# A change to a kernel

A Trainium2 kernel in raw Bass. Each change is traced through the code before it is run; then its result is given, and at the end why.

## The inputs

From the reference program:

~~~python
D_MODEL = 1024
BATCH = 1
SEQ = 2048
DEPTH = 2
GRID_W = 64
CTX_LEN = 256
N_MIXERS = 2
N_A = (DEPTH + 1) // 2
N_B = DEPTH // 2
N_HEADS = 8
NOPE_DIM = 128
ROPE_DIM = 64
V_DIM = 128
Q_LORA = 384
KV_LORA = 256
ATTN_W = N_HEADS * V_DIM
MLA_IN = Q_LORA + KV_LORA + ROPE_DIM + ATTN_W
ROPE_BASE = 10000.0
Q_BLOCK = 128
CONV_W = D_MODEL
CONV_K = 31
CONV_PAD = CONV_K // 2
EPS = 1e-6
kernel_name = "hybrid_mla_conformer_prefix_dit"
_drawn_inputs = setup_inputs
def setup_inputs(seed: int = 0) -> dict:
    key = jax.random.key(seed)
    ks = iter(jax.random.split(key, 32))
    f32 = jnp.float32
    def nrm(shape, scale):
        return jax.random.normal(next(ks), shape, f32) * scale
    d = D_MODEL
    return {
        "x": nrm((BATCH, SEQ, d), 1.0),
        "c": nrm((BATCH, d), 1.0),
        "ctx": nrm((BATCH, CTX_LEN, d), 1.0),
        "c_ctx": nrm((d,), 1.0),
        "w_mod": nrm((DEPTH, d, 3 * d), 0.3 * d ** -0.5),
        "b_mod": nrm((DEPTH, 3 * d), 0.01),
        "g_pre": 1.0 + nrm((DEPTH, d), 0.02),
        "g_post": 1.0 + nrm((DEPTH, d), 0.02),
        "mla_w_in": nrm((N_A, d, MLA_IN), d ** -0.5),
        "mla_g_q": 1.0 + nrm((N_A, Q_LORA), 0.02),
        "mla_w_uq": nrm((N_A, Q_LORA, N_HEADS * (NOPE_DIM + ROPE_DIM)), Q_LORA ** -0.5),
        "mla_g_kv": 1.0 + nrm((N_A, KV_LORA), 0.02),
        "mla_w_ukv": nrm((N_A, KV_LORA, N_HEADS * (NOPE_DIM + V_DIM)), KV_LORA ** -0.5),
        "mla_w_o": nrm((N_A, ATTN_W, d), ATTN_W ** -0.5),
        "cv_w_in": nrm((N_B, d, 3 * CONV_W), d ** -0.5),
        "cv_w_dw": nrm((N_B, CONV_K, 1, CONV_W), CONV_K ** -0.5),
        "cv_b_dw": nrm((N_B, CONV_W), 0.01),
        "cv_g_ln": 1.0 + nrm((N_B, CONV_W), 0.02),
        "cv_b_ln": nrm((N_B, CONV_W), 0.01),
        "cv_w_o": nrm((N_B, CONV_W, d), CONV_W ** -0.5),
    }
def setup_inputs(seed=0):
    import zlib
    import numpy as np
    out = dict(_drawn_inputs(seed))
    spreads = {}
    factors = {'ctx': 5.01,
     'c_ctx': 3.106,
     'b_mod': 3.262,
     'g_pre': 8.0,
     'g_post': 8.0,
     'mla_g_q': 8.0,
     'mla_g_kv': 8.0,
     'cv_b_dw': 46.778,
     'cv_g_ln': 35.909,
     'cv_b_ln': 64.0}
    for name, (base, spread) in spreads.items():
        noise = np.random.default_rng([zlib.crc32(name.encode()), seed]).standard_normal(out[name].shape)
        drawn = base * np.exp(spread * noise) if base else spread * noise
        out[name] = __import__('jax').numpy.asarray(drawn.astype(out[name].dtype))
    for name, factor in factors.items():
        out[name] = (out[name] * factor).astype(out[name].dtype)
    return out
~~~

## The kernel

This version passes the check below. Parts that the changes do not touch are left out, as marked.

~~~python
from contextlib import ExitStack
import numpy as np
import concourse.bass as bass
from concourse import mybir
F32 = mybir.dt.float32
F32R = mybir.dt.float32r
ALU = mybir.AluOpType
ACT = mybir.ActivationFunctionType
AXX = mybir.AxisListType.X
P = 128
D = 1024
KD = D // P
SEQ, CTX = 2048, 256
TOK = SEQ + CTX
BLK = 512
NBLK = SEQ // BLK
HEADS, NOPE, ROPE, VDIM = 8, 128, 64, 128
QL, KVL = 384, 256
KQ, KKV = QL // P, KVL // P
CONV_K, PAD = 31, 15
PHASES = 8
CCH = P // PHASES
NCOL = SEQ // PHASES
# ... lines 24 to 30 left out
MOD_FIRST = 2 * KD
# ... lines 32 to 36 left out
    def __init__(self, eng, sem, base=0):
        self.eng, self.sem, self.base, self.n = eng, sem, base, 0
# ... lines 39 to 45 left out
    def sem(self, name):
        return self.nc.alloc_semaphore(name=name)
    def sems(self, name, n):
        return [self.sem(f"{name}{i}") for i in range(n)]
def root_mean(nc, net, out, sums, n):
    return nc.scalar.activation(out, sums, ACT.Sqrt, scale=1.0 / n, bias=net.eps[:])
def split3(nc, out, whi, wlo, xhi, xlo, first, last):
    nc.tensor.matmul(out, whi, xhi, start=first, stop=False)
    nc.tensor.matmul(out, whi, xlo, start=False, stop=False)
    return nc.tensor.matmul(out, wlo, xhi, start=False, stop=last)
def scale_rows(nc, net, l, streams):
    scale = 3 * KD * l + KD
# ... lines 58 to 67 left out
def front(nc, net):
    R = BLK // P
    MR = 7
    hid = [(net.x, b * BLK, R, 0) for b in range(NBLK)] + [(net.ctx, 0, CTX // P, 1)]
    first_tile = [sum(t for _, _, t, _ in hid[:b]) for b in range(len(hid) + 1)]
# ... lines 73 to 100 left out
    with nc.cleanup_on_exit(), ExitStack() as st:
        sb = lambda n, s, d=F32: st.enter_context(nc.sbuf_tensor("fr_" + n, s, d))
        hhi, hlo = sb("hhi", [P, 2, KD, BLK], F32R), sb("hlo", [P, 2, KD, BLK], F32R)
        xt = sb("x", [P, R, D])
        tmp = sb("tmp", [P, 2, BLK])
        wst = sb("w", [P, 2, D])
        whi, wlo = sb("whi", [P, 3, D], F32R), sb("wlo", [P, 3, D], F32R)
        lat = sb("lat", [P, MR * D])
        raw = lat[:, 0:6 * BLK].rearrange("p (m n) -> p m n", m=6)
        xn = lat[:, 6 * BLK:11 * BLK].rearrange("p (m n) -> p m n", m=5)
# ... lines 111 to 113 left out
        rs = sb("rs", [P, 2, BLK])
# ... lines 115 to 118 left out
        ob, rob = sb("ob", [P, 4, BLK]), sb("rob", [P, 2, BLK])
        junk = tmp.rearrange("p a n -> p (a n)")
# ... lines 121 to 123 left out
        sx, rx = sb("sx", [P, R]), sb("rx", [P, R])
        gq, gkv = sb("gq", [P, KQ]), sb("gkv", [P, KKV])
        ps = st.enter_context(nc.psum_tensor("fr_ps", [P, 4, BLK], F32))
        T = st.enter_context(nc.psum_tensor("fr_T", [P, 2, BLK], F32))
        SUM = st.enter_context(nc.psum_tensor("fr_sum", [P, 2, BLK], F32))
        s_mw, s_w, s_x = net.sems("fr_mod_in", MR), net.sems("fr_w_in", 2), net.sems("fr_x_in", R)
        s_st, s_rst = net.sems("fr_stored", 4), net.sems("fr_rstored", 2)
# ... lines 131 to 136 left out
        mod, amul, cc = net.mod, net.amul, net.cc
        block = st.enter_context(nc.Block())
# ... lines 139 to 155 left out
            def load_x(b):
                src, row, tiles, _ = hid[b]
                for r in range(tiles):
                    sp.dma_start(xt[:, r], src[row + r * P:row + (r + 1) * P, :]).then_inc(s_x[r], 16)
            def load_w(g):
                name = seq[g][1]
                c = CHUNKS.index(name if name[0] != "C" else "R" + name[1])
                n = width_of(name)
                sp.dma_start(wst[:, g % 2, 0:n], net.w_front[c, :, 0:n]).then_inc(s_w[g % 2], 16)
# ... lines 165 to 222 left out
            def transposes(b, k):
                _, _, tiles, _ = hid[b]
                n = b * KD + k
                if k == 0:
                    pe.wait_ge(s_xv, sum((hid[x][2] + 1) // 2 for x in range(b + 1)))
                    pe.wait_ge(s_xg, sum(hid[x][2] // 2 for x in range(b + 1)))
                if n >= 2:
                    pe.wait_ge(s_h, n - 1)
                for r in range(tiles):
                    mm = nc.tensor.transpose(T[:, n % 2, r * P:(r + 1) * P], xt[:, r, k * P:(k + 1) * P], net.ident[:])
                mm.then_inc(s_T, 1)
# ... lines 234 to 292 left out
            def statistics(b, first=0, last=R):
                for r in range(first, min(last, hid[b][2])):
                    act.wait_ge(s_x[r], 16 * sum(r < h[2] for h in hid[:b + 1]))
                    if b or r:
                        act.wait_ge(s_ss, first_tile[b] + r)
                        act.wait_ge(s_hlo, b * KD)
                    nc.scalar.activation(junk[:], xt[:, r], ACT.Square, accum_out=sx[:, r:r + 1]).then_inc(s_ss, 1)
# ... lines 300 to 306 left out
            def w_high(g):
                n = width_of(seq[g][1])
                act.wait_ge(s_w[g % 2], 16 * (g // 2 + 1))
                if g >= 3:
                    act.wait_ge(s_out, first_out[g - 2])
                nc.scalar.activation(whi[:, g % 3, 0:n], wst[:, g % 2, 0:n], ACT.Copy).then_inc(s_whi, 1)
            def modulated(b, k):
                _, _, tiles, s = hid[b]
                n = b * KD + k
                act.wait_ge(s_T, n + 1)
                if n >= 2:
                    act.wait_ge(s_hlo, n - 1)
                nc.scalar.activation(tmp[:, n % 2, 0:tiles * P], T[:, n % 2, 0:tiles * P], ACT.Identity,
                                     scale=amul[:, 0, k, s:s + 1], bias=mod[:, k, s:s + 1]).then_inc(s_h, 1)
# ... lines 321 to 417 left out
        def normalise(eng, r):
            return eng.tensor_scalar(xt[:, r], xt[:, r], rx[:, r:r + 1], None, ALU.mult)
        @block.vector
        def _(dve):
            def inverse(b):
                dve.wait_ge(s_rt, b + 1)
                r = rx[:, 0:hid[b][2]]
                nc.vector.reciprocal(r, r).then_inc(s_rx, 1)
                dve.wait_ge(s_rx, b + 1)
                for r in range(0, hid[b][2], 2):
                    normalise(nc.vector, r).then_inc(s_xv, 1)
            def w_low(g):
                n = width_of(seq[g][1])
                dve.wait_ge(s_whi, g + 1)
                nc.vector.tensor_tensor(wlo[:, g % 3, 0:n], wst[:, g % 2, 0:n], whi[:, g % 3, 0:n].bitcast(F32),
                                        ALU.subtract).then_inc(s_wlo, 1)
# ... lines 434 to 488 left out
            for i in range(MOD_FIRST):
# ... lines 490 to 492 left out
                for s in range(2):
                    if i:
                        dve.wait_ge(s_mdot, 2 * i + s - 1)
                    nc.vector.scalar_tensor_tensor(out=mjunk[:, s], in0=mwst[:, i % MR], scalar=1.0, in1=cb[:, s],
                                                   op0=ALU.mult, op1=ALU.mult,
                                                   accum_out=msum[:, i, s:s + 1]).then_inc(s_mdot, 1)
# ... lines 499 to 508 left out
            for g, (t, name) in enumerate(seq):
# ... lines 510 to 549 left out
                for o, (kind, i, e, w, ctx) in enumerate(outs[g], first_out[g]):
                    if by_dve[o]:
                        dve.wait_ge(s_out, o + 1)
                        rotate(roped[o] + t + 1, ps[:, o % 4], s_evd)
        @block.gpsimd
        def _(pool):
            for b, (_, _, tiles, _) in enumerate(hid):
# ... lines 557 to 671 stand in the diff
    slots = list(range(NKT // 2)) + ["den"] + list(range(NKT // 2, NKT))
    cuts = [0, 5, 10, 14, SLOTS]
    TAIL = 2
    KEARLY = 2
    with nc.cleanup_on_exit(), ExitStack() as st:
        sb = lambda n, s, d=F32: st.enter_context(nc.sbuf_tensor("at_" + n, s, d))
# ... lines 678 to 697 left out
        og = sb("og", [P, 2, BLK])
        wmod = sb("wmod", [P, 2, KD, P])
        gp = sb("gp", [P, 2 * KD])
        gpT = sb("gpT", [2 * KD, P])
        S = st.enter_context(nc.psum_tensor("at_S", [P, NCHUNK, BLK], F32))
        T = st.enter_context(nc.psum_tensor("at_T", [P, 2, BLK], F32))
# ... lines 704 to 712 left out
        s_mused, s_mprod, s_mstep, s_mod, s_amul, s_gp, s_gpT, s_row, s_rowst = (
# ... lines 714 to 720 left out
        block = st.enter_context(nc.Block())
# ... lines 722 to 1128 left out
        def _(pool):
# ... lines 1130 to 1146 left out
            def diagonal_low(h, j, i):
# ... lines 1148 to 1151 left out
                nc.gpsimd.tensor_tensor(dgx[:], net.ident[:], rl[:, i % 2:i % 2 + 1].to_broadcast([P, P]),
                                        ALU.mult).then_inc(s_dgx, 1)
                pool.wait_ge(s_dgx, t + 1)
                nc.gpsimd.tensor_tensor(dglo[:, j % 2, i * P:(i + 1) * P], dgx[:],
                                        dghi[:, j % 2, i * P:(i + 1) * P].bitcast(F32), ALU.subtract).then_inc(s_dg, 1)
# ... lines 1157 to 1170 left out
            with pool.Fori(1, HEADS - 1) as h:
                for j in range(NBH):
                    phase(h, j)
            for j in range(NBH):
# ... lines 1175 to 1303 stand in the diff
    with nc.cleanup_on_exit(), ExitStack() as st:
        sb = lambda n, s, d=F32: st.enter_context(nc.sbuf_tensor("ci_" + n, s, d))
        wst = sb("w", [P, 3, D])
        whi, wlo = sb("whi", [P, 3, D], F32R), sb("wlo", [P, 3, D], F32R)
        sig = sb("sig", [P, 2, BLK])
        ub, gb = sb("ub", [P, 2, PHASES, BLK // PHASES]), sb("gb", [P, 2, PHASES, BLK // PHASES])
        raw = sb("raw", [P, 4, NCOL])
# ... lines 1311 to 1318 left out
        ps = st.enter_context(nc.psum_tensor("ci_ps", [P, 8, BLK], F32))
        s_w = net.sems("ci_w_in", 3)
        s_ust, s_gst, s_zst = net.sems("ci_u_stored", 2), net.sems("ci_g_stored", 2), net.sems("ci_z_stored", 2)
        s_raw = net.sems("ci_raw_in", 4)
        (s_const, s_pad, s_taps, s_whi, s_wlo, s_ab, s_g, s_sig, s_mul, s_thi, s_tlo, s_uhi, s_ulo, s_bhi, s_blo, s_cv,
# ... lines 1324 to 1331 stand in the diff
        TAIL = ("G0", "G1", 0, 1, 2, "G2", 3, 4, 5, "G3", 6, 7)
        def loop(eng, body):
            body(0, True, False)
            body(1, False, False)
            with eng.Fori(2, GROUPS - 1) as g:
                body(g, False, False)
            body(GROUPS - 1, False, True)
        def load_w(sp, g, s):
            sp.dma_start(wst[:, s], net.cv_w_in[bass.ds(g * 3 + s, 1)].rearrange("a p n -> p (a n)")
                         ).then_inc(s_w[s], 16)
        def columns(dram, g, b):
            return dram[bass.ds(g, 1), :, :, b * (BLK // PHASES):(b + 1) * (BLK // PHASES)].rearrange(
                "a c s n -> c (a s) n")
        def load_u(sp, g, q):
            sp.dma_start(raw[:, q % 4], net.u_chunks[bass.ds(g * CH + q, 1)].rearrange("a p n -> p (a n)")
# ... lines 1347 to 1356 stand in the diff
            def store_gate(g, b):
                sp.wait_ge(s_mul, g * 8 + (NBLK + b + 1))
                sp.dma_start(columns(net.gate1, g, b), gb[:, b % 2]).then_inc(s_gst[b % 2], 16)
# ... lines 1360 to 1367 left out
            def body(g, first, last):
                if not first:
                    sp.wait_ge(s_tlo, g)
                sp.dma_start(taps[:], net.taps[bass.ds(g, 1)].rearrange("a p q t -> p (a q) t")).then_inc(s_taps, 16)
                for n in range(CH):
# ... lines 1373 to 1376 left out
                    if not last and n < 3:
                        sp.wait_ge(s_wlo, g * 3 + (n + 1))
# ... lines 1379 to 1401 left out
        def w_high(act, g, s, first):
            act.wait_ge(s_w[s], g * 16 + 16)
            if not first:
                if s == G:
                    act.wait_ge(s_g, g * NBLK)
                else:
                    act.wait_ge(s_ab, g * 2 * NBLK)
# ... lines 1409 to 1416 stand in the diff
                nc.scalar.activation(sig[:, n % 2], src, ACT.Sigmoid).then_inc(s_sig, 1)
            def u_high(g, q):
                act.wait_ge(s_raw[q % 4], g * 32 + 16 * (q // 4 + 1))
                if not isinstance(g, int) or g or q >= 2:
                    act.wait_ge(s_cv, g * CH + (q - 1))
                nc.scalar.activation(uhi[:, q % 2, HALO:HALO + NCOL], raw[:, q % 4], ACT.Copy).then_inc(s_uhi, 1)
            def evict_z(g, q):
# ... lines 1424 to 1427 left out
                nc.scalar.activation(zb[:, q % 2], ps[:, 6 + q % 2, 0:NCOL], ACT.Identity,
                                     bias=bdw[:, bass.ds(g * CH + q, 1)]).then_inc(s_z, 1)
                if not (isinstance(g, int) and g == 0 and q == 0):
                    square(g * CH + (q - 1))
            def square(n):
                act.wait_ge(s_zs, n + 1)
                nc.scalar.activation(d[:], d[:], ACT.Square).then_inc(s_dsq, 1)
# ... lines 1435 to 1437 left out
            def body(g, first, last):
# ... lines 1439 to 1480 left out
        def _(dve):
# ... lines 1482 to 1485 left out
            def w_low(g, s):
                dve.wait_ge(s_whi, g * 3 + (s + 1))
                nc.vector.tensor_tensor(wlo[:, s], wst[:, s], whi[:, s].bitcast(F32), ALU.subtract).then_inc(s_wlo, 1)
# ... lines 1489 to 1521 left out
            def body(g, first, last):
# ... lines 1523 to 1546 left out
                nc.vector.tensor_tensor(tlo[:], taps[:], thi[:].bitcast(F32), ALU.subtract).then_inc(s_tlo, 1)
# ... lines 1548 to 1550 left out
                else:
# ... lines 1552 to 1554 left out
                    for x in TAIL[1:]:
                        if isinstance(x, int):
                            if x + 2 < CH:
                                band_and_low(g, x + 2)
# ... lines 1559 to 1566 stand in the diff
        def _(pe):
# ... lines 1568 to 1573 stand in the diff
            def convolve(g, q):
                pe.wait_ge(s_ulo, g * CH + (q + 1))
# ... lines 1576 to 1579 left out
                for j in range(OFFS):
                    w = [t[:, q % 2, j].rearrange("p c f -> p (c f)") for t in (bhi, blo)]
                    mm = split3(nc, ps[:, 6 + q % 2, 0:NCOL], w[0], w[1], uhi[:, q % 2, j:j + NCOL],
                                ulo[:, q % 2, j:j + NCOL], j == 0, j == OFFS - 1)
                mm.then_inc(s_cv, 1)
            def gate(g, b):
# ... lines 1586 to 1590 left out
                product(g, G, n % 6, b).then_inc(s_g, 1)
            def body(g, first, last):
                for b in range(NBLK):
                    for s in (B, A):
                        n = 2 * b + s
                        if b == 0:
                            pe.wait_ge(s_wlo, g * 3 + (s + 1))
# ... lines 1598 to 1622 left out
        def _(pool):
            def bands(g):
                pool.wait_ge(s_tlo, g + 1)
                for q in range(CH):
                    if not isinstance(g, int) or g or q >= 2:
                        pool.wait_ge(s_cv, g * CH + (q - 1))
                    nc.gpsimd.tensor_tensor(blo[:, q % 2], *banded(tlo[:, q]), ALU.mult).then_inc(s_blo, 1)
            pool.wait_ge(s_const, 32)
            bands(0)
            with pool.Fori(1, GROUPS) as g:
                bands(g)
def conv_out(nc, net, z0, zs, qs):
    W = NCOL
    TB = W // P
    NB = SEQ // W
    HK = KD // 2
    WR = 6
    PARTS = P // PHASES
    EACH = D // PARTS
    with nc.cleanup_on_exit(), ExitStack() as st:
        sb = lambda n, s, d=F32: st.enter_context(nc.sbuf_tensor("co_" + n, s, d))
        wst = sb("w", [P, WR, D])
        whi, wlo = sb("whi", [P, KD, D], F32R), sb("wlo", [P, KD, D], F32R)
# ... lines 1646 to 1649 left out
        mu, rs = sb("mu", [P, 2, W]), sb("rs", [P, 2, W])
# ... lines 1651 to 1653 left out
        xt = sb("x", [P, 2, D])
        gp, tmp, junk = sb("gp", [P, D]), sb("tmp", [P, D]), sb("junk", [P, D])
        ob = sb("ob", [P, 2, D])
        ss, rr = sb("ss", [P, 2]), sb("rr", [P, 2])
        ps = st.enter_context(nc.psum_tensor("co_ps", [P, 2, D], F32))
        pst = st.enter_context(nc.psum_tensor("co_stat", [P, 2, BLK], F32))
        pall = st.enter_context(nc.psum_tensor("co_all", [P, BLK], F32))
        s_w, s_z, s_gt = net.sems("co_w_in", WR), net.sems("co_z_in", 2), net.sems("co_gt_in", 2)
        s_x, s_st = net.sems("co_x_in", 2), net.sems("co_stored", 2)
# ... lines 1663 to 1666 left out
        block = st.enter_context(nc.Block())
# ... lines 1668 to 1676 left out
            def load_x(b, u):
                sp.dma_start(xt[:, u], rows(net.x1, b, u)).then_inc(s_x[u], 16)
# ... lines 1679 to 1723 left out
            def stat(b, u):
                n = b * TB + u
                act.wait_ge(s_y, n + 1)
                if n:
                    act.wait_ge(s_ss, n)
                if n >= 2:
                    act.wait_ge(s_tmp, n - 1)
                nc.scalar.activation(junk[:], ps[:, u], ACT.Square, accum_out=ss[:, u:u + 1]).then_inc(s_ss, 1)
                act.wait_ge(s_ss, n + 1)
                root_mean(nc, net, rr[:, u:u + 1], ss[:, u:u + 1], D).then_inc(s_mr, 1)
# ... lines 1734 to 1764 left out
            def normalise(b):
                dve.wait_ge(s_rt, b + 1)
                nc.vector.reciprocal(rs[:, b % 2], rs[:, b % 2]).then_inc(s_rs, 1)
                dve.wait_ge(s_rs, b + 1)
                for half in range(2):
                    k = slice(half * HK, (half + 1) * HK)
                    dve.wait_ge(s_zc, 2 * b + (half + 1))
                    nc.vector.tensor_tensor(z[:, b % 2, k], z[:, b % 2, k],
                                            rs[:, b % 2].unsqueeze(1).to_broadcast([P, HK, W]),
                                            ALU.mult).then_inc(s_zn, 1)
# ... lines 1775 to 1786 left out
            def residual(b, u):
                n = b * TB + u
                dve.wait_ge(s_mr, n + 1)
                nc.vector.reciprocal(rr[:, u:u + 1], rr[:, u:u + 1]).then_inc(s_rr, 1)
                dve.wait_ge(s_rr, n + 1)
                nc.vector.scalar_tensor_tensor(out=tmp[:], in0=ps[:, u], scalar=rr[:, u:u + 1], in1=gp[:],
                                               op0=ALU.mult, op1=ALU.mult).then_inc(s_tmp, 1)
                dve.wait_ge(s_tmp, n + 1)
                dve.wait_ge(s_x[u], 16 * (b + 1))
                if b:
                    dve.wait_ge(s_st[u], 16 * b)
                nc.vector.tensor_tensor(ob[:, u], tmp[:], xt[:, u], ALU.add).then_inc(s_out, 1)
# ... lines 1799 to 1841 left out
        def _(pe):
            def statistics(b):
                if b:
                    pe.wait_ge(s_rt, b)
                nc.tensor.matmul(pst[:, 0, 0:W], pick[:, b], m[:], start=True, stop=True).then_inc(s_stat, 1)
                nc.tensor.matmul(pst[:, 1, 0:W], pick[:, b], m2[:], start=True, stop=True).then_inc(s_stat, 1)
# ... lines 1848 to 1854 left out
            for b in range(NB):
                for u in range(TB):
# ... lines 1857 to 1859 left out
                    tok = slice(u * P, (u + 1) * P)
                    for h in range(2):
                        c = slice(h * BLK, (h + 1) * BLK)
                        for k in range(KD):
                            if u == 0 and h == 0 and k % HK == 0:
                                pe.wait_ge(s_vlo, 2 * b + (k // HK + 1))
                            if n == 0 and h == 0:
                                pe.wait_ge(s_wlo, k + 1)
                            mm = split3(nc, ps[:, u, c], vhi[:, b % 2, k, tok], vlo[:, b % 2, k, tok],
# ... lines 1869 to 1871 left out
                    mm.then_inc(s_y, 1)
def build(nc, io, out):
    with ExitStack() as stack:
        net = Net(nc, stack)
        sb = lambda n, s, d=F32: stack.enter_context(nc.sbuf_tensor(n, s, d))
        scratch = lambda n, s: nc.dram_tensor(n, s, F32, kind="Internal").ap()
        net.x, net.ctx, net.c_cols, net.out = io["x"], io["ctx"], io["c_cols"], out
        net.w_mod, net.b_mod, net.g_pre, net.g_post = io["w_mod"], io["b_mod"], io["g_pre"], io["g_post"]
        net.c_rows, net.w_modr, net.w_front, net.g_q, net.g_kv = (
            io[n] for n in ("c_rows", "w_modr", "w_front", "g_q", "g_kv"))
        net.w_o0, net.cv_w_in, net.taps, net.b_dw = io["w_o0"], io["cv_w_in"], io["taps"], io["b_dw"]
        net.g_ln, net.b_ln, net.w_o1 = io["g_ln"], io["b_ln"], io["w_o1"]
        net.ident_in, net.mask_in, net.phase_in, net.rope_tab = (io[n] for n in ("ident", "mask", "phase", "rope_tab"))
        net.gate0 = scratch("silu_gate0", [HEADS, P, SEQ])
        net.qn = scratch("q_nope", [HEADS, P, SEQ])
        net.qr = scratch("q_rope", [HEADS // 2, P, SEQ])
        net.qr_heads = net.qr.rearrange("t (e p) n -> (t e) p n", e=2)
        net.kn = scratch("k_nope", [HEADS, P, TOK])
        net.kr = scratch("k_rope", [P, TOK])
# ... lines 1891 to 1896 stand in the diff
        net.z_chunks = net.z_phases.rearrange("g (q c) s n -> (g q) (c s) n", c=CCH)
        net.gate1 = scratch("silu_gate1", [KD, P, PHASES, NCOL])
        net.gp_row = scratch("gate_rows", [2 * KD, P])
        net.gp_flat = net.gp_row.rearrange("(l k) p -> l (k p)", l=2)
        net.ident, net.ones = sb("ident", [P, P]), sb("ones", [P, P])
        net.eps = sb("eps", [P, 1])
        net.mod = sb("mod", [P, 6 * KD, 2])
        net.amul = sb("amul", [P, 2, KD, 2])
        net.cc = sb("c_silu", [P, KD, 2])
        net.bm = sb("b_mod", [P, MOD_TILES])
        net.gpre, net.gpost = sb("g_pre", [P, 2, KD]), sb("g_post", [P, 2, KD])
        front(nc, net)
        attention(nc, net)
        attn_out(nc, net)
        z0, zs, qs = (sb(n, [P, NCOL]) for n in ("z_first", "z_sum", "z_square_sum"))
# ... lines 1912 to 1918 stand in the diff
    half = ROPE // 2
    freqs = (1.0 / (np.float32(10000.0) ** (np.arange(0, half, 2, dtype=np.float32) / np.float32(half)))).astype(
        np.float32)
    pos = np.arange(SEQ)
# ... lines 1923 to 1932 left out
def layout(i):
    a = {k: np.asarray(v) for k, v in i.items()}
    tiles = lambda w: w.reshape(w.shape[0] // P, P, -1, P).transpose(2, 1, 0, 3)
# ... lines 1936 to 1985 left out
~~~

## The check

Each version is built for the chip and then run in the instruction-level simulator with its race detector on. The run must end, and the outputs must be finite and agree with the reference within bounds. A version can fail by a data race, a semaphore race, a deadlock, NaN or inf, wrong values, a read of memory that it has not written, or a refusal by the build. The simulator fills memory that was never written with NaN and refuses most reads of bytes that still belong to an earlier tile.

## Change 1, to the kernel above

~~~diff
--- before.py
+++ after.py
@@ -557,115 +557,6 @@
                 pool.wait_ge(s_rx, b + 1)
                 for r in range(1, tiles, 2):
                     normalise(nc.gpsimd, r).then_inc(s_xg, 1)
-def hidden(nc, net, layer, x_dram, ctx_dram, hhi, hlo):
-    tag = f"hid{layer}_"
-    R = BLK // P
-    blocks = [(x_dram, b * BLK, R, 0) for b in range(NBLK)]
-    if ctx_dram is not None:
-        blocks.append((ctx_dram, 0, CTX // P, 1))
-    first_tile = [sum(t for _, _, t, _ in blocks[:b]) for b in range(len(blocks) + 1)]
-    with nc.cleanup_on_exit(), ExitStack() as st:
-        sb = lambda n, s, d=F32: st.enter_context(nc.sbuf_tensor(tag + n, s, d))
-        xt = sb("x", [P, 2, R, D])
-        junk = sb("junk", [P, D])
-        tmp = sb("tmp", [P, KD, BLK])
-        ss = sb("ss", [P, 2, R])
-        rs = sb("rs", [P, 2, R])
-        ps = st.enter_context(nc.psum_tensor(tag + "ps", [P, KD, BLK], F32))
-        s_x = net.sems(tag + "x_in", 2 * R)
-        s_ss, s_rt, s_rs, s_xrv, s_xrg, s_tile, s_tr, s_h, s_hi, s_lo = (
-            net.sem(tag + n) for n in ("ss", "rt", "rs", "xrv", "xrg", "tile", "tr", "h", "hi", "lo"))
-        mod, amul = net.mod, net.amul
-        block = st.enter_context(nc.Block())
-        @block.sync
-        def _(sp):
-            for b, (src, row, tiles, _) in enumerate(blocks):
-                for r in range(tiles):
-                    if b >= 2:
-                        if r < R - 1:
-                            sp.wait_ge(s_tile, (b - 2) * (R - 1) + r + 1)
-                        else:
-                            sp.wait_ge(s_tr, (b - 1) * KD)
-                    sp.dma_start(xt[:, b % 2, r], src[row + r * P:row + (r + 1) * P, :]).then_inc(
-                        s_x[b % 2 * R + r], 16)
-        @block.scalar
-        def _(act):
-            def statistics(b):
-                tiles, u = blocks[b][2], b % 2
-                if b >= 2:
-                    act.wait_ge(s_rs, b - 1)
-                for r in range(tiles):
-                    act.wait_ge(s_x[u * R + r], (b // 2 + 1) * 16)
-                    if b or r:
-                        act.wait_ge(s_ss, first_tile[b] + r)
-                    nc.scalar.activation(junk[:], xt[:, u, r], ACT.Square, accum_out=ss[:, u, r:r + 1]).then_inc(
-                        s_ss, 1)
-                act.wait_ge(s_ss, first_tile[b + 1])
-                if b >= 2:
-                    act.wait_ge(s_xrv, first_tile[b - 1] // 2)
-                    act.wait_ge(s_xrg, first_tile[b - 1] // 2)
-                root_mean(nc, net, rs[:, u, 0:tiles], ss[:, u, 0:tiles], D).then_inc(s_rt, 1)
-            def modulated(b):
-                _, _, tiles, stream = blocks[b]
-                for k in range(KD):
-                    act.wait_ge(s_tr, b * KD + k + 1)
-                    if b:
-                        act.wait_ge(s_lo, (b - 1) * KD + k + 1)
-                    nc.scalar.activation(tmp[:, k, 0:tiles * P], ps[:, k, 0:tiles * P], ACT.Identity,
-                                         scale=amul[:, layer, k, stream:stream + 1],
-                                         bias=mod[:, 3 * KD * layer + k, stream:stream + 1]).then_inc(s_h, 1)
-            statistics(0)
-            for b in range(len(blocks)):
-                if b + 1 < len(blocks):
-                    statistics(b + 1)
-                modulated(b)
-        def normalise(eng, b, r):
-            return eng.tensor_scalar(xt[:, b % 2, r], xt[:, b % 2, r], rs[:, b % 2, r:r + 1], None, ALU.mult)
-        @block.vector
-        def _(dve):
-            def inverse(b):
-                dve.wait_ge(s_rt, b + 1)
-                r = rs[:, b % 2, 0:blocks[b][2]]
-                nc.vector.reciprocal(r, r).then_inc(s_rs, 1)
-            def normalised(b, r):
-                dve.wait_ge(s_rs, b + 1)
-                normalise(nc.vector, b, r).then_inc(s_xrv, 1)
-            inverse(0)
-            for r in range(0, R, 2):
-                normalised(0, r)
-            for b, (_, _, tiles, _) in enumerate(blocks):
-                nxt = b + 1 if b + 1 < len(blocks) else None
-                for k in range(KD):
-                    h, l = (t[:, k, b * BLK:b * BLK + tiles * P] for t in (hhi, hlo))
-                    t = tmp[:, k, 0:tiles * P]
-                    if nxt and k == 0:
-                        inverse(nxt)
-                    if nxt and k in (0, 2) and k < blocks[nxt][2]:
-                        normalised(nxt, k)
-                    dve.wait_ge(s_h, b * KD + k + 1)
-                    nc.vector.tensor_copy(h, t).then_inc(s_hi, 1)
-                    dve.wait_ge(s_hi, b * KD + k + 1)
-                    nc.vector.tensor_tensor(l, t, h.bitcast(F32), ALU.subtract).then_inc(s_lo, 1)
-        @block.gpsimd
-        def _(pool):
-            for b, (_, _, tiles, _) in enumerate(blocks):
-                pool.wait_ge(s_rs, b + 1)
-                for r in range(1, tiles, 2):
-                    normalise(nc.gpsimd, b, r).then_inc(s_xrg, 1)
-        @block.tensor
-        def _(pe):
-            for b, (_, _, tiles, _) in enumerate(blocks):
-                for r in range(tiles):
-                    pe.wait_ge(s_xrg if r % 2 else s_xrv, (first_tile[b] + r) // 2 + 1)
-                    for k in range(KD):
-                        if r == 0 and b:
-                            pe.wait_ge(s_h, (b - 1) * KD + k + 1)
-                        t = nc.tensor.transpose(ps[:, k, r * P:(r + 1) * P], xt[:, b % 2, r, k * P:(k + 1) * P],
-                                                net.ident[:])
-                        if r == tiles - 1:
-                            t.then_inc(s_tr, 1)
-                        elif k == KD - 1:
-                            t.then_inc(s_tile, 1)
 def attention(nc, net):
     QT = BLK // P
     NBH = SEQ // BLK
@@ -1175,129 +1066,183 @@
                 phase(HEADS - 1, j, j == NBH - 1)
 def attn_out(nc, net):
     W = 256
-    NB = SEQ // W
     TB = W // P
+    NT = SEQ // P
+    R = BLK // P
+    WR = 4
     with nc.cleanup_on_exit(), ExitStack() as st:
         sb = lambda n, s, d=F32: st.enter_context(nc.sbuf_tensor("ao_" + n, s, d))
-        wst = sb("w", [P, KD, D])
+        wst = sb("w", [P, WR, D])
         whi, wlo = sb("whi", [P, KD, D], F32R), sb("wlo", [P, KD, D], F32R)
         oin = sb("oin", [P, 2, KD, W])
         ohi, olo = sb("ohi", [P, 2, KD, W], F32R), sb("olo", [P, 2, KD, W], F32R)
-        xt = sb("x", [P, 2 * TB, D])
+        xt = sb("x", [P, 4, D])
         gp = sb("gp", [P, D])
         tmp = sb("tmp", [P, D])
         junk = sb("junk", [P, D])
         ob = sb("ob", [P, 2, D])
-        ss, rs = sb("ss", [P, 4]), sb("rs", [P, 4])
-        ps = st.enter_context(nc.psum_tensor("ao_ps", [P, 4, D], F32))
-        s_w, s_o = net.sems("ao_w_in", KD), net.sems("ao_o_in", 2)
-        s_x, s_st = net.sems("ao_x_in", 2 * TB), net.sems("ao_stored", 2)
-        (s_gp, s_whi, s_wlo, s_ohi, s_olo, s_y, s_ss, s_rt, s_rs, s_tmp, s_x1) = (
-            net.sem("ao_" + n) for n in ("gp", "whi", "wlo", "ohi", "olo", "y", "ss", "rt", "rs", "tmp", "x1"))
+        xn = sb("xn", [P, R, D])
+        hb = sb("hb", [P, 4, BLK])
+        ss, rr = sb("ss", [P, NT]), sb("rr", [P, NT])
+        sx, rx = sb("sx", [P, NT]), sb("rx", [P, NT])
+        ps = st.enter_context(nc.psum_tensor("ao_ps", [P, 3, D], F32))
+        T = st.enter_context(nc.psum_tensor("ao_T", [P, 2, BLK], F32))
+        s_w, s_o = net.sems("ao_w_in", WR), net.sems("ao_o_in", 2)
+        s_x, s_st, s_hst = net.sems("ao_x_in", 4), net.sems("ao_stored", 2), net.sems("ao_h_stored", 4)
+        (s_gp, s_whi, s_wlo, s_ohi, s_olo, s_y, s_ss, s_rt, s_rs, s_tmp, s_x1, s_sx, s_rtx, s_rx, s_xn, s_T, s_h) = (
+            net.sem("ao_" + n) for n in (
+                "gp", "whi", "wlo", "ohi", "olo", "y", "ss", "rt", "rs", "tmp", "x1", "sx", "rtx", "rx", "xn", "T", "h"))
+        mod, amul = net.mod, net.amul
         block = st.enter_context(nc.Block())
-        def nxt(i, r):
-            return (i, 1) if r == 0 else (i + 1, 0)
-        def loop(eng, body):
-            body(0, False)
-            with eng.Fori(1, NB // 2 - 1) as i:
-                body(i, False)
-            body(NB // 2 - 1, True)
-        def load_o(sp, i, r):
-            sp.dma_start(oin[:, r], net.og[:, :, bass.ds(i * (2 * W) + r * W, W)].rearrange("k p n -> p k n")
-                         ).then_inc(s_o[r], 16)
-        def load_x(sp, i, s):
-            sp.dma_start(xt[:, s], net.x[bass.ds(i * (2 * W) + s * P, P), :]).then_inc(s_x[s], 16)
+        def turned(n):
+            t = n // R - 1
+            return (t, range(0, KD // 2)) if n % R == 0 and t >= 0 else (t, range(KD // 2, KD)) if n % R == 1 and t >= 0 \
+                else (t, range(0))
         @block.sync
         def _(sp):
-            load_o(sp, 0, 0)
+            def load_o(p):
+                sp.dma_start(oin[:, p % 2], net.og[:, :, p * W:(p + 1) * W].rearrange("k p n -> p k n")
+                             ).then_inc(s_o[p % 2], 16)
+            def load_x(n):
+                sp.dma_start(xt[:, n % 4], net.x[n * P:(n + 1) * P, :]).then_inc(s_x[n % 4], 16)
+            def store_h(t, k):
+                n = t * KD + k
+                sp.wait_ge(s_h, n + 1)
+                sp.dma_start(net.h1[k, :, t * BLK:(t + 1) * BLK], hb[:, n % 4]).then_inc(s_hst[n % 4], 16)
+            load_o(0)
             for k in range(KD):
-                sp.dma_start(wst[:, k], net.w_o0[:, k]).then_inc(s_w[k], 16)
-            load_o(sp, 0, 1)
+                if k >= WR:
+                    sp.wait_ge(s_wlo, k - WR + 1)
+                sp.dma_start(wst[:, k % WR], net.w_o0[:, k]).then_inc(s_w[k % WR], 16)
+            load_o(1)
             sp.dma_start(gp[:], net.gp_flat[0:1, :].to_broadcast([P, D])).then_inc(s_gp, 16)
-            for s in range(2 * TB):
-                load_x(sp, 0, s)
-            def body(i, last):
-                for r in range(2):
-                    if not last:
-                        sp.wait_ge(s_olo, i * 2 + (r + 1))
-                        load_o(sp, i + 1, r)
-                    for s in range(TB * r, TB * r + TB):
-                        sp.wait_ge(s_x1, i * 4 + (s + 1))
-                        sp.dma_start(net.x1[bass.ds(i * (2 * W) + s * P, P), :], ob[:, s % 2]
-                                     ).then_inc(s_st[s % 2], 16)
-                        if not last:
-                            load_x(sp, i + 1, s)
-            loop(sp, body)
+            for n in range(4):
+                load_x(n)
+            for n in range(NT):
+                if n % TB == 0 and n // TB + 2 < NT // TB:
+                    sp.wait_ge(s_olo, n // TB + 1)
+                    load_o(n // TB + 2)
+                t, ks = turned(n)
+                for k in ks:
+                    store_h(t, k)
+                sp.wait_ge(s_x1, n + 1)
+                sp.dma_start(net.x1[n * P:(n + 1) * P, :], ob[:, n % 2]).then_inc(s_st[n % 2], 16)
+                if n + 4 < NT:
+                    load_x(n + 4)
+            for k in range(KD):
+                store_h(NBLK - 1, k)
             for k in range(2):
-                sp.wait_ge(s_st[k], 16 * SEQ // P // 2)
-        def o_high(act, i, r):
-            act.wait_ge(s_o[r], i * 16 + 16)
-            if not isinstance(i, int) or i:
-                act.wait_ge(s_y, i * 4 + TB * (r - 1))
-            nc.scalar.activation(ohi[:, r], oin[:, r], ACT.Copy).then_inc(s_ohi, 1)
+                sp.wait_ge(s_st[k], 16 * NT // 2)
+            for k in range(4):
+                sp.wait_ge(s_hst[k], 16 * NBLK * KD // 4)
         @block.scalar
         def _(act):
-            o_high(act, 0, 0)
+            def o_high(p):
+                act.wait_ge(s_o[p % 2], 16 * (p // 2 + 1))
+                if p >= 2:
+                    act.wait_ge(s_y, TB * (p - 1))
+                nc.scalar.activation(ohi[:, p % 2], oin[:, p % 2], ACT.Copy).then_inc(s_ohi, 1)
+            def stat(n):
+                act.wait_ge(s_y, n + 1)
+                if n:
+                    act.wait_ge(s_sx, n)
+                nc.scalar.activation(junk[:], ps[:, n % 3], ACT.Square, accum_out=ss[:, n:n + 1]).then_inc(s_ss, 1)
+                act.wait_ge(s_ss, n + 1)
+                root_mean(nc, net, rr[:, n:n + 1], ss[:, n:n + 1], D).then_inc(s_rt, 1)
+            def stat_x1(n):
+                act.wait_ge(s_x1, n + 1)
+                act.wait_ge(s_ss, n + 1)
+                nc.scalar.activation(junk[:], ob[:, n % 2], ACT.Square, accum_out=sx[:, n:n + 1]).then_inc(s_sx, 1)
+                act.wait_ge(s_sx, n + 1)
+                root_mean(nc, net, rx[:, n:n + 1], sx[:, n:n + 1], D).then_inc(s_rtx, 1)
+            def modulated(t, k):
+                n = t * KD + k
+                act.wait_ge(s_T, n + 1)
+                if n >= 4:
+                    act.wait_ge(s_hst[n % 4], 16 * (n // 4))
+                nc.scalar.activation(hb[:, n % 4], T[:, n % 2], ACT.Identity, scale=amul[:, 1, k, 0:1],
+                                     bias=mod[:, 3 * KD + k, 0:1]).then_inc(s_h, 1)
+            o_high(0)
             for k in range(KD):
-                act.wait_ge(s_w[k], 16)
-                nc.scalar.activation(whi[:, k], wst[:, k], ACT.Copy).then_inc(s_whi, 1)
-            def body(i, last):
-                for r in range(2):
-                    if not (last and r):
-                        o_high(act, *nxt(i, r))
-                    for s in range(TB * r, TB * r + TB):
-                        act.wait_ge(s_y, i * 4 + (s + 1))
-                        if not isinstance(i, int) or i:
-                            act.wait_ge(s_tmp, i * 4 + (s - 3))
-                        nc.scalar.activation(junk[:], ps[:, s], ACT.Square, accum_out=ss[:, s:s + 1]).then_inc(s_ss, 1)
-                        act.wait_ge(s_ss, i * 4 + (s + 1))
-                        root_mean(nc, net, rs[:, s:s + 1], ss[:, s:s + 1], D).then_inc(s_rt, 1)
-            loop(act, body)
+                act.wait_ge(s_w[k % WR], 16 * (k // WR + 1))
+                nc.scalar.activation(whi[:, k], wst[:, k % WR], ACT.Copy).then_inc(s_whi, 1)
+            for n in range(NT):
+                if n % TB == 0 and n // TB + 1 < NT // TB:
+                    o_high(n // TB + 1)
+                stat(n)
+                t, ks = turned(n)
+                for k in ks:
+                    modulated(t, k)
+                stat_x1(n)
+            for k in range(KD):
+                modulated(NBLK - 1, k)
         @block.vector
         def _(dve):
-            def o_low(i, r):
-                dve.wait_ge(s_ohi, i * 2 + (r + 1))
-                nc.vector.tensor_tensor(olo[:, r], oin[:, r], ohi[:, r].bitcast(F32), ALU.subtract).then_inc(s_olo, 1)
-            o_low(0, 0)
+            def o_low(p):
+                dve.wait_ge(s_ohi, p + 1)
+                nc.vector.tensor_tensor(olo[:, p % 2], oin[:, p % 2], ohi[:, p % 2].bitcast(F32),
+                                        ALU.subtract).then_inc(s_olo, 1)
+            def residual(n):
+                dve.wait_ge(s_rt, n + 1)
+                nc.vector.reciprocal(rr[:, n:n + 1], rr[:, n:n + 1]).then_inc(s_rs, 1)
+                dve.wait_ge(s_rs, n + 1)
+                nc.vector.scalar_tensor_tensor(out=tmp[:], in0=ps[:, n % 3], scalar=rr[:, n:n + 1], in1=gp[:],
+                                               op0=ALU.mult, op1=ALU.mult).then_inc(s_tmp, 1)
+                dve.wait_ge(s_tmp, n + 1)
+                dve.wait_ge(s_x[n % 4], 16 * (n // 4 + 1))
+                if n >= 2:
+                    dve.wait_ge(s_st[n % 2], 16 * (n // 2))
+                nc.vector.tensor_tensor(ob[:, n % 2], tmp[:], xt[:, n % 4], ALU.add).then_inc(s_x1, 1)
+            def normalise(n):
+                dve.wait_ge(s_rtx, n + 1)
+                nc.vector.reciprocal(rx[:, n:n + 1], rx[:, n:n + 1]).then_inc(s_rx, 1)
+                dve.wait_ge(s_rx, n + 1)
+                if n >= R:
+                    dve.wait_ge(s_T, n // R * KD)
+                nc.vector.tensor_scalar(xn[:, n % R], ob[:, n % 2], rx[:, n:n + 1], None, ALU.mult).then_inc(s_xn, 1)
+            o_low(0)
             for k in range(KD):
                 dve.wait_ge(s_whi, k + 1)
-                nc.vector.tensor_tensor(wlo[:, k], wst[:, k], whi[:, k].bitcast(F32),
+                nc.vector.tensor_tensor(wlo[:, k], wst[:, k % WR], whi[:, k].bitcast(F32),
                                         ALU.subtract).then_inc(s_wlo, 1)
             dve.wait_ge(s_gp, 16)
-            def body(i, last):
-                for r in range(2):
-                    if not (last and r):
-                        o_low(*nxt(i, r))
-                    for s in range(TB * r, TB * r + TB):
-                        dve.wait_ge(s_rt, i * 4 + (s + 1))
-                        nc.vector.reciprocal(rs[:, s:s + 1], rs[:, s:s + 1]).then_inc(s_rs, 1)
-                        dve.wait_ge(s_rs, i * 4 + (s + 1))
-                        nc.vector.scalar_tensor_tensor(out=tmp[:], in0=ps[:, s], scalar=rs[:, s:s + 1], in1=gp[:],
-                                                       op0=ALU.mult, op1=ALU.mult).then_inc(s_tmp, 1)
-                        dve.wait_ge(s_tmp, i * 4 + (s + 1))
-                        dve.wait_ge(s_x[s], i * 16 + 16)
-                        if s >= 2 or not isinstance(i, int) or i:
-                            dve.wait_ge(s_st[s % 2], i * 32 + 16 * (s // 2))
-                        nc.vector.tensor_tensor(ob[:, s % 2], tmp[:], xt[:, s], ALU.add).then_inc(s_x1, 1)
-            loop(dve, body)
+            for n in range(NT):
+                if n % TB == 0 and n // TB + 1 < NT // TB:
+                    o_low(n // TB + 1)
+                residual(n)
+                normalise(n)
         @block.tensor
         def _(pe):
-            def body(i, last):
-                for r in range(2):
-                    pe.wait_ge(s_olo, i * 2 + (r + 1))
-                    for s in range(TB * r, TB * r + TB):
-                        if not isinstance(i, int) or i:
-                            pe.wait_ge(s_tmp, i * 4 + (s - 3))
-                        tok = slice((s % TB) * P, (s % TB + 1) * P)
-                        for n in range(2):
-                            c = slice(n * BLK, (n + 1) * BLK)
-                            for k in range(KD):
-                                if isinstance(i, int) and i == 0 and s == 0 and n == 0:
-                                    pe.wait_ge(s_wlo, k + 1)
-                                mm = split3(nc, ps[:, s, c], ohi[:, r, k, tok], olo[:, r, k, tok],
-                                            whi[:, k, c], wlo[:, k, c], k == 0, k == KD - 1)
-                        mm.then_inc(s_y, 1)
-            loop(pe, body)
+            def transposes(t, k):
+                n = t * KD + k
+                pe.wait_ge(s_xn, (t + 1) * R)
+                if n >= 2:
+                    pe.wait_ge(s_h, n - 1)
+                for r in range(R):
+                    mm = nc.tensor.transpose(T[:, n % 2, r * P:(r + 1) * P], xn[:, r, k * P:(k + 1) * P], net.ident[:])
+                mm.then_inc(s_T, 1)
+            for n in range(NT):
+                pe.wait_ge(s_olo, n // TB + 1)
+                if n >= 3:
+                    pe.wait_ge(s_tmp, n - 2)
+                p, tok = n // TB % 2, slice((n % TB) * P, (n % TB + 1) * P)
+                t, ks = turned(n)
+                for h in range(2):
+                    c = slice(h * BLK, (h + 1) * BLK)
+                    for k in range(KD):
+                        if n == 0 and h == 0:
+                            pe.wait_ge(s_wlo, k + 1)
+                        mm = split3(nc, ps[:, n % 3, c], ohi[:, p, k, tok], olo[:, p, k, tok],
+                                    whi[:, k, c], wlo[:, k, c], k == 0, k == KD - 1)
+                    if h == 0 and n % R == 1:
+                        for k in ks:
+                            transposes(t, k)
+                mm.then_inc(s_y, 1)
+                if n % R == 0:
+                    for k in ks:
+                        transposes(t, k)
+            for k in range(KD):
+                transposes(NBLK - 1, k)
 def conv_in(nc, net, hhi, hlo, z0, zs, qs):
     GROUPS = D // P
     CH = P // CCH
@@ -1324,8 +1269,15 @@
          s_z, s_zero, s_z0, s_d, s_zs, s_dsq, s_qs) = (net.sem("ci_" + n) for n in (
              "const", "pad", "taps", "whi", "wlo", "ab", "g", "sig", "mul", "thi", "tlo", "uhi", "ulo", "bhi", "blo",
              "cv", "z", "zero", "z0", "d", "zs", "dsq", "qs"))
+        s_h = net.sems("ci_h_in", 4)
+        s_hhi, s_hlo = net.sem("ci_hhi"), net.sem("ci_hlo")
+        staged = [t[:, r].rearrange("p s n -> p (s n)") for t in (gb,) for r in range(2)] + [
+            raw[:, 2 * r:2 * r + 2].rearrange("p s n -> p (s n)") for r in range(2)]
+        NH = NBLK * KD
         block = st.enter_context(nc.Block())
         B, A, G = range(3)
+        def h_tile(t, n):
+            return t[:, n % KD, n // KD * BLK:(n // KD + 1) * BLK]
         def banded(t):
             return (t.rearrange("p (j f) -> p j f", j=OFFS).unsqueeze(2).to_broadcast([P, OFFS, CCH, PHASES]),
                     mask[:].unsqueeze(1).unsqueeze(3).to_broadcast([P, OFFS, CCH, PHASES]))
@@ -1347,10 +1299,20 @@
                          ).then_inc(s_raw[q % 4], 16)
         @block.sync
         def _(sp):
-            for s in range(3):
-                load_w(sp, 0, s)
+            def load_h(n):
+                sp.dma_start(staged[n % 4], net.h1[n % KD, :, n // KD * BLK:(n // KD + 1) * BLK]).then_inc(s_h[n % 4], 16)
+            load_w(sp, 0, B)
+            for n in range(4):
+                load_h(n)
+            load_w(sp, 0, A)
             sp.dma_start(mask[:], net.mask_in).then_inc(s_const, 16)
             sp.dma_start(bdw[:], net.b_dw).then_inc(s_const, 16)
+            for n in range(4, NH):
+                sp.wait_ge(s_hlo, n - 3)
+                load_h(n)
+                if n == KD:
+                    load_w(sp, 0, G)
+            sp.wait_ge(s_hlo, NH)
             def store_u(g, b):
                 sp.wait_ge(s_mul, g * 8 + (b + 1))
                 sp.dma_start(columns(net.u_phases, g, b), ub[:, b % 2]).then_inc(s_ust[b % 2], 16)
@@ -1409,8 +1371,15 @@
             nc.scalar.activation(whi[:, s], wst[:, s], ACT.Copy).then_inc(s_whi, 1)
         @block.scalar
         def _(act):
-            for s in (B, A):
-                w_high(act, 0, s, True)
+            def h_high(n):
+                act.wait_ge(s_h[n % 4], 16 * (n // 4 + 1))
+                nc.scalar.activation(h_tile(hhi, n), staged[n % 4], ACT.Copy).then_inc(s_hhi, 1)
+            w_high(act, 0, B, True)
+            for n in range(4):
+                h_high(n)
+            w_high(act, 0, A, True)
+            for n in range(4, NH):
+                h_high(n)
             def sigmoid(g, n, src, first):
                 if not first or n >= 2:
                     act.wait_ge(s_mul, g * 8 + (n - 1))
@@ -1559,8 +1528,16 @@
                             chunk_sums(g, x)
                         else:
                             gate(g, int(x[1]))
-            for s in (B, A):
-                w_low(0, s)
+            def h_low(n):
+                dve.wait_ge(s_hhi, n + 1)
+                nc.vector.tensor_tensor(h_tile(hlo, n), staged[n % 4], h_tile(hhi, n).bitcast(F32),
+                                        ALU.subtract).then_inc(s_hlo, 1)
+            w_low(0, B)
+            for n in range(4):
+                h_low(n)
+            w_low(0, A)
+            for n in range(4, NH):
+                h_low(n)
             loop(dve, body)
             add_squares(GROUPS * CH - 1)
         @block.tensor
@@ -1568,6 +1545,8 @@
             def product(g, s, bank, b):
                 for k in range(KD):
                     cols = slice(b * BLK, (b + 1) * BLK)
+                    if isinstance(g, int) and g == 0 and s == B:
+                        pe.wait_ge(s_hlo, b * KD + k + 1)
                     mm = split3(nc, ps[:, bank], whi[:, s, k * P:(k + 1) * P], wlo[:, s, k * P:(k + 1) * P],
                                 hhi[:, k, cols], hlo[:, k, cols], k == 0, k == KD - 1)
                 return mm
@@ -1891,6 +1870,7 @@
         net.v = scratch("values", [NKT, P, HEADS * VDIM])
         net.og = scratch("attn_gated", [HEADS, P, SEQ])
         net.x1 = scratch("x1", [SEQ, D])
+        net.h1 = scratch("h1", [KD, P, SEQ])
         net.u_phases = scratch("u_phases", [KD, P, PHASES, NCOL])
         net.u_chunks = net.u_phases.rearrange("g (q c) s n -> (g q) (c s) n", c=CCH)
         net.z_phases = scratch("z_phases", [KD, P, PHASES, NCOL])
@@ -1912,7 +1892,6 @@
         with ExitStack() as st:
             hhi = st.enter_context(nc.sbuf_tensor("h1hi", [P, KD, SEQ], F32R))
             hlo = st.enter_context(nc.sbuf_tensor("h1lo", [P, KD, SEQ], F32R))
-            hidden(nc, net, 1, net.x1, None, hhi, hlo)
             conv_in(nc, net, hhi, hlo, z0, zs, qs)
         conv_out(nc, net, z0, zs, qs)
 def constants():
~~~

### Trace

1. Hunks in order.
 - `hidden` is deleted, along with its buffers, PSUM and semaphores.
 - `attn_out` is rewritten. It has unrolled loops over NT = 16 token tiles, a `wst` ring of 4, `ps` of 3 slots, a new `T` of 2 slots, and new `xn`, `hb`, `sx`, `rx`. New semaphores are `s_hst`, `s_sx`, `s_rtx`, `s_rx`, `s_xn`, `s_T`, `s_h`, and the function `turned` is new.
 - `conv_in` gains `s_h` (4), `s_hhi`, `s_hlo`, `staged` views of `gb` and `raw`, and `h_tile`.
 - `conv_in` sync loads h1 through `staged`. Scalar and vector split it into `hhi`/`hlo`, and the tensor engine waits on `s_hlo`.
 - `build` adds DRAM `net.h1` and drops the `hidden` call.

2. Space in `attn_out`. SBUF per partition: wst 16 KiB, whi+wlo 64, oin 16, ohi+olo 32, xt 16, gp+tmp+junk 12, ob 8, xn 16, hb 8, which is 188 KiB plus small tiles. The Trainium skill gives about 208 KiB usable. PSUM: `ps` takes 3 × 4 KiB = 6 banks and `T` takes 2, so 8 of 8. Both fit.

3. Weight ring. Sync waits `s_wlo, k - WR + 1` before reloading: k = 4 waits for 1, k = 7 for 4. Scalar waits `16 * (k // WR + 1)`. `wlo` is made after `whi` (`s_whi, k + 1`), so both readers of `wst[:, k % 4]` are finished at the reload. One DMA is in flight per semaphore.

4. First trips, n = 0 to 3. Is `ob[:, n % 2]` overwritten too soon at n = 2? `residual(2)` waits `s_st[0]` ≥ 16, so the store of tile 0 has landed. The scalar reader, `stat_x1(0)`, is covered because `normalise(0)` waited `s_rtx` ≥ 1, earlier on the vector queue. `normalise(0)`'s own read precedes on that queue and is covered by the vector engine's wait for `s_rs` ≥ 2 in `residual(1)`, on the increment of a later vector instruction.

5. `junk` and `ps`. `stat(n)` waits `s_sx, n` and `stat_x1(n)` waits `s_ss, n + 1`, so the two writers of `junk` alternate. For `ps`, the tensor engine at n = 3 waits `s_tmp` ≥ 1, meaning tile 0 has been read by the vector engine, and by scalar before it through `s_rt`. Slots lie in different banks, so no overlap of readers and writer in a bank arises here.

6. oin/ohi at n = 2: `o_high(2)` waits `s_y` ≥ 2, so tiles 0 and 1 no longer need `ohi[:, 0]`. `o_low(2)` waits `s_ohi` ≥ 3, which carries the same fact. Sync's `load_o(2)` at n = 0 waits `s_olo` ≥ 1. Closed by those lines.

7. n = 4, the first with transposes. `turned(4)` gives t = 0, ks = 0..3. The tensor engine finishes both halves, posts `s_y` = 5, and only then runs `transposes(0, 0..3)`. These wait `s_xn` ≥ 4, reached by `normalise(3)`. Transpose 2 waits `s_h` ≥ 1 and transpose 3 waits `s_h` ≥ 2. Scalar at n = 4 runs `stat(4)` (needs `s_y` ≥ 5, already posted; `s_sx` ≥ 4, posted by `stat_x1(3)`), then `modulated(0, 0..3)`. So `s_h` climbs to 4. This trip completes.

8. n = 5. `turned(5)` gives t = 0, ks = 4..7. On the tensor engine these sit inside the half loop: `if h == 0 and n % R == 1:` runs `transposes(t, k)` before h = 1, and `mm.then_inc(s_y, 1)` comes after h = 1. So `s_y` stays at 5 until all four transposes have been issued. Do those transposes depend on anything that needs `s_y` = 6?
 - Transpose 4 waits `s_h` ≥ 3: met.
 - Transpose 5 waits `s_h` ≥ 4: met.
 - Transpose 6 waits `pe.wait_ge(s_h, n - 1)`, that is `s_h` ≥ 5.

9. Who posts the fifth `s_h`? Only `modulated` increments it, and `modulated(0, 4)` has index 4, so it is the fifth. Scalar's loop at n = 5 is `stat(n)`, then `for k in ks: modulated(t, k)`, then `stat_x1(n)`. `stat(5)` opens with `act.wait_ge(s_y, n + 1)`, that is `s_y` ≥ 6. Before it, n = 4 issued only k = 0..3.

10. Is there any way round? The sixth `s_y` comes only from tile 5's last matmul, behind transpose 6 on the tensor queue. The skill says matmuls run in program order and only weight loads are pulled ahead, and the explicit wait sits in that stream. Scalar waits for `s_y` ≥ 6 before `modulated(0, 4)`; tensor waits for `s_h` ≥ 5 before producing it. Two slots of `T` hold transposes 4 and 5, but four are issued ahead of `s_y`. The cycle is closed on every schedule.

11. The other engines at that point: vector waits in `residual(5)` for `s_rt` ≥ 6, and sync waits in `store_h(0, 4)` for `s_h` ≥ 5. Neither can break the cycle.

12. `conv_in`, briefly. `load_h(n)` for n ≥ 4 waits `s_hlo, n - 3`, freeing the same `staged` slot. Tile n = b*KD + k matches the tensor engine's `s_hlo, b * KD + k + 1`. `sp.wait_ge(s_hlo, NH)` protects `raw` before `load_u`. The order B, four tiles, A is the same on sync, scalar and vector, so no cycle appears there. `h1` is stored fully before the block ends: `16 * NBLK * KD // 4` = 128 per semaphore, eight stores each.

13. Weighing: steps 2 to 7 and 12 show no earlier failure in the printed lines. The cycle of steps 8 to 10 is certain at tile 5 of `attn_out`, before `conv_in` begins. The forecast is that the run stops there with tensor waiting on `s_h` ≥ 5 and scalar on `s_y` ≥ 6.

Verdict before the run: it deadlocks (chance of passing: 2 in 100).

### Result

The version deadlocked.

~~~text
DeadlockException: Deadlock detected!
simulate(): machine quiescent with 16 timeline(s) still parked — deadlock:
  Core 0: PE waits for ACT, ACT waits for PE.
  The program has branches, so an instruction said to be still to come may never run.
  Core 0: PE is stuck at I-15125 (Matmult, kernel.py:1222): ao_h (Sem132) is 4 and must be >= 5. ACT I-14370 (Activation, kernel.py:1163) would add 1, but comes 4 instructions after I-14364, where ACT is stuck; 27 more instructions would add to it.
  Core 0: ACT is stuck at I-14364 (EventSemaphore, just before kernel.py:1149): ao_y (Sem121) is 5 and must be >= 6. PE I-15158 (Matmult, kernel.py:55) would add 1, but comes 32 instructions after I-15125, where PE is stuck; 1
~~~

## Trying a fix

Steps 8 to 10 found it: PE holds at `ao_h` 4 of 5 in transpose 6, ACT at `ao_y` 5 of 6 in `stat(5)`. Repair: issue `modulated` before `stat`. This keeps the transposes between the halves of tile 5.

~~~diff
--- before.py
+++ after.py
@@ -1170,8 +1170,8 @@
                 if n % TB == 0 and n // TB + 1 < NT // TB:
                     o_high(n // TB + 1)
-                stat(n)
                 t, ks = turned(n)
                 for k in ks:
                     modulated(t, k)
+                stat(n)
                 stat_x1(n)
             for k in range(KD):
~~~

At n = 5 the scalar engine can raise `s_h` to 8 without `s_y` = 6. At n = 4 the transposes follow tile 4's matmuls and need nothing from `stat(4)`. `normalise(4)` waits for `s_T` of 8, but `s_x1` of 5 precedes it, so `stat_x1(4)` can finish. Buffers and counts stay as they were. The remaining risk is a fault in `conv_in`, which this run never reached and whose lines are partly left out. Chance of passing: 89 in 100.

The patched version passed the check.

The run confirms that the cycle at tile 5 is gone and that the outputs agree with the reference in the simulator; it was not run on a chip. The patch cures the fault but adds more order than needed: where `n % R == 0`, tensor posts `s_y` before its transposes, so `stat(n)` could stay first. Its overlap with those transposes is given up.

## Why change 1 failed

Where work placed ahead of a completion increment on one queue outnumbers its slots, its consumer must drain all but what the slots hold before it waits for the increment. The rule comes from the code's in-order streams and waits. Before the change, `hidden` transposed in a block of its own, with no product's `s_y` in between. The Trainium skill's page on hangs lists an unsatisfiable set of semaphore waits as a cause, so a chip would hang too (not run).

The trace in hindsight. Steps 8 to 10 decided it.

Step 11 is false in "vector waits in `residual(5)` for `s_rt` ≥ 6". Vector still has `normalise(4)` to finish, and there n >= R gives `dve.wait_ge(s_T, n // R * KD)`, that is 8. Only transposes 0 to 5 were issued, so `s_T` reaches at most 6 and `residual(5)` is not reached. The step's conclusion, that vector cannot break the cycle, holds. For the same reason "This trip completes" in step 7 is true of tensor and scalar but not of vector, which stays in `normalise(4)`.

The patched version leaves `conv_in` and the `attn_out` buffers as they were, which settles the doubts of steps 2 to 6 and 12 for the simulator only.

To carry over. When work is moved on its queue ahead of a completion increment, check that the consuming engine drains all of that work but what the buffer slots hold before it waits for the increment (here two `T` slots and four transposes, so at least two must be drained).
